# A change to a kernel

A Trainium2 kernel in Tile. Each change is traced through the code before it is run; then its result is given, and at the end why.

## The inputs

From the reference program:

~~~python
D_MODEL = 1024
BATCH = 1
SEQ = 256
DEPTH = 2
PLE_DIM = 256
D_FF = 2816
EPS = 1e-6
ROPE_THETA = 500000.0
ROPE_FRACTION = 4
NEG_BIG = -1e30
A_HEAD_DIM = 64
A_HEADS_PER_GROUP = 4
A_GROUPS = ((128, 1), (512, 4), (2048, 16))
A_HEADS = A_HEADS_PER_GROUP * len(A_GROUPS)
A_WIDTH = A_HEADS * A_HEAD_DIM
A_OUT = A_HEADS_PER_GROUP * A_HEAD_DIM
B_HEADS = 8
B_DK = 128
B_DV = 96
B_QK_WIDTH = B_HEADS * B_DK
B_WIDTH = B_HEADS * B_DV
B_CHUNK = 32
C_HEADS = 6
C_NOPE = 128
C_ROPE = 64
C_V = 128
C_Q_RANK = 384
C_KV_RANK = 256
C_ROPE_THETA = 10000.0
C_WIDTH = C_HEADS * C_V
C_QBLOCK = 128
N_BRANCHES = 3
IN_SIZES = (A_WIDTH, A_WIDTH, A_WIDTH, B_QK_WIDTH, B_QK_WIDTH, B_WIDTH, B_WIDTH, C_Q_RANK, C_KV_RANK, C_ROPE, N_BRANCHES * D_MODEL)
IN_WIDTH = sum(IN_SIZES)
kernel_name = 'hybrid_gated_parallel_mixer_trunk'
F32 = jnp.float32
_drawn_inputs = setup_inputs
def setup_inputs(seed: int = 0) -> dict:
    key = jax.random.key(seed)
    ks = jax.random.split(key, 32)
    L = DEPTH
    D = D_MODEL
    def w(k, shape, fan_in):
        return jax.random.normal(k, shape, F32) * fan_in ** -0.5
    def gain(k, shape):
        return 1.0 + 0.05 * jax.random.normal(k, shape, F32)
    return {
        'x': jax.random.normal(ks[0], (BATCH, SEQ, D), F32),
        'p': jax.random.normal(ks[1], (DEPTH, BATCH, SEQ, PLE_DIM), F32),
        'norm_ffn1': gain(ks[2], (L, D)),
        'w_ffn1_up': w(ks[3], (L, D, 2 * D_FF), D),
        'w_ffn1_down': w(ks[4], (L, D_FF, D), D_FF),
        'norm_mix': gain(ks[5], (L, D)),
        'w_in': w(ks[6], (L, D, IN_WIDTH), D),
        'b_lb_logits': 0.1 * jax.random.normal(ks[7], (L, B_QK_WIDTH), F32),
        'b_gnorm': gain(ks[8], (L, B_DV)),
        'c_q_norm': gain(ks[9], (L, C_Q_RANK)),
        'w_c_qb': w(ks[10], (L, C_Q_RANK, C_HEADS * (C_NOPE + C_ROPE)), C_Q_RANK),
        'c_kv_norm': gain(ks[11], (L, C_KV_RANK)),
        'w_c_kvb': w(ks[12], (L, C_KV_RANK, C_HEADS * (C_NOPE + C_V)), C_KV_RANK),
        'w_branch_a': w(ks[13], (L, A_OUT, D), A_OUT),
        'w_branch_b': w(ks[14], (L, B_WIDTH, D), B_WIDTH),
        'w_branch_c': w(ks[15], (L, C_WIDTH, D), C_WIDTH),
        'w_out': w(ks[16], (L, D, D), D),
        'norm_ffn2': gain(ks[17], (L, D)),
        'w_ffn2_up': w(ks[18], (L, D, 2 * D_FF), D),
        'w_ffn2_down': w(ks[19], (L, D_FF, D), D_FF),
        'norm_ple': gain(ks[20], (L, D)),
        'w_ple_gate': w(ks[21], (L, D, D), D),
        'w_ple_proj': w(ks[22], (L, PLE_DIM, D), PLE_DIM),
        'norm_final': gain(ks[23], (D,)),
    }
def setup_inputs(seed=0):
    import zlib
    import numpy as np
    out = dict(_drawn_inputs(seed))
    spreads = {}
    factors = {'b_gnorm': 2.72,
     'c_q_norm': 8.0,
     'c_kv_norm': 5.975,
     'norm_ple': 4.914,
     'b_lb_logits': 3.3}
    for name, (base, spread) in spreads.items():
        noise = np.random.default_rng([zlib.crc32(name.encode()), seed]).standard_normal(out[name].shape)
        drawn = base * np.exp(spread * noise) if base else spread * noise
        out[name] = jnp.asarray(drawn.astype(out[name].dtype))
    for name, factor in factors.items():
        out[name] = (out[name] * factor).astype(out[name].dtype)
    return out
~~~

## The kernel

This version passes the check below. Parts that the changes do not touch are left out, as marked.

~~~python
import numpy as np
import concourse.bacc as bacc
import concourse.bass as bass
import concourse.tile as tile
from concourse import mybir
from concourse.bass_utils import run_bass_kernel_spmd
F32 = mybir.dt.float32
F32R = mybir.dt.float32r
BF16 = mybir.dt.bfloat16
I32 = mybir.dt.int32
AF = mybir.ActivationFunctionType
OP = mybir.AluOpType
# ... lines 13 to 15 left out
NEG = -1e30
# ... lines 17 to 19 left out
A_SCALE = 64 ** -0.5
C_SCALE = 192 ** -0.5
# ... lines 22 to 27 stand in the diff
    ang = np.arange(SEQ, dtype=f)[:, None] * inv[None, :]
    c, s = np.cos(ang), np.sin(ang)
    t = np.stack([np.concatenate([c, c], 1), np.concatenate([-s, s], 1)], 1)
    return np.ascontiguousarray(t.reshape(2, 128, 2, dim).transpose(1, 0, 2, 3).reshape(128, -1), dtype=f)
def shape_consts():
# ... lines 33 to 39 left out
    mask_a = np.where(np.concatenate([ok_diag, ok_off], 1), f(0), f(NEG)).astype(f)
    mask_c = np.where(np.concatenate([d > -999, d >= 0], 1), f(0), f(NEG)).astype(f)
    reset = np.broadcast_to((np.arange(512) % 32 != 0).astype(f), (128, 512))
    cf = np.concatenate([np.eye(128, dtype=f), mask_a, mask_c, reset, rope_consts(16, 500000.0),
                         rope_consts(64, 10000.0)], 1)
    mask_b = ((i // 32 == j // 32) & (i <= j)).astype(np.int32)
# ... lines 46 to 51 stand in the diff
class Build:
# ... lines 53 to 58 stand in the diff
        raw = self.wraw.tile([128, 1024], F32, name="raw")
        nc.sync.dma_start(raw[:, :m].rearrange("p (k n) -> p k n", k=k), ap)
# ... lines 61 to 66 left out
        with self.tc.high_priority(offset=SPLIT_AHEAD):
# ... lines 68 to 72 left out
    def mm3(self, out, ah, al, bh, bl, start, stop):
        mm = self.nc.tensor.matmul
        mm(out, ah, bh, start=start, stop=False)
        mm(out, ah, bl, start=False, stop=False)
        mm(out, al, bh, start=False, stop=stop)
    def hl(self, h, l, src, gain=None):
        nc = self.nc
        if gain is None:
            nc.scalar.copy(h, src)
            nc.vector.tensor_tensor(l, src, h.bitcast(F32), op=OP.subtract)
        else:
            nc.scalar.activation(h, src, AF.Copy, scale=gain)
            nc.vector.scalar_tensor_tensor(l, src, gain, h.bitcast(F32), op0=OP.mult, op1=OP.subtract)
# ... lines 86 to 95 left out
        pt = self.pt.tile([128, 4, 128], F32, name="pt")
# ... lines 97 to 113 left out
        self.next = gcol
# ... lines 115 to 128 left out
        nc.scalar.activation(jk, xs, AF.Square, accum_out=self.ss[t][:, half:half + 1])
# ... lines 130 to 136 left out
    def ffn(self, wup, wdown, gcol_next, mid=None):
        nc = self.nc
        rstd = self.rstd
        acc = {}
        def down(b, d, hT, t, first, last):
            for half in range(2):
                if first:
                    acc[t, half] = self.acc.tile([128, 512], F32, name="acc", tag="acc")
# ... lines 145 to 150 left out
        def hid(pu, t):
            sg = self.tm.tile([128, 256], F32, name="sg", tag="tm")
            hd = self.tm.tile([128, 256], F32, name="hd", tag="tm")
# ... lines 154 to 166 left out
        for b in range(FB):
            pu = [self.pu.tile([128, 2, 256], F32, name="pu") for t in range(2)]
            us = []
            for q in range(4):
                raw = self.wraw.tile([128, 1024], F32, name="raw")
# ... lines 172 to 179 left out
            hh = self.fh.tile([128, 2, 256], F32R, name="fh")
            ll = self.fl.tile([128, 2, 256], F32R, name="fl")
# ... lines 182 to 188 left out
            if b < FB - 1:
# ... lines 190 to 193 left out
                pt = self.pt.tile([128, 2, 256], F32, name="pt")
                for t in range(2):
                    hid_t(pt, hds[t], t)
# ... lines 197 to 204 stand in the diff
                    pt = self.pt.tile([128, 2, 128], F32, name="pt")
                    for f in range(2):
                        nc.tensor.transpose(pt[:, f, :], hds[t][:, f * 128:(f + 1) * 128], self.ident)
                    self.hl(hh[:, :, t * 128:(t + 1) * 128], ll[:, :, t * 128:(t + 1) * 128], pt)
# ... lines 209 to 214 stand in the diff
        xh, xl = self.xth, self.xtl
        for half in range(2):
            us = [self.unit(self.rows(w, q * 256, 2, half * 512, 512), 2, 512) for q in range(4)]
            for t in range(2):
                ps = self.acc.tile([128, 512], F32, name="sq", tag="acc")
                for q in range(4):
                    for k in range(2):
                        kk = q * 2 + k
                        self.mm3(ps, xh[t][:, kk, :], xl[t][:, kk, :], us[q].h[:, k, :], us[q].l[:, k, :],
                                 q == 0 and k == 0, q == 3 and k == 1)
                consume(t, half, ps)
# ... lines 226 to 239 stand in the diff
            for t in range(2):
                ps = self.pu.tile([128, 512], F32, name="pu")
                for k in range(2):
                    self.mm3(ps, hh[:, k, t * 128:(t + 1) * 128], ll[:, k, t * 128:(t + 1) * 128],
# ... lines 244 to 257 left out
    def proj(self, w, c0, n, evac):
        us = [self.unit(self.rows(w, q * 256, 2, c0, n), 2, n) for q in range(4)]
        pu = [self.pu.tile([128, 512], F32, name="pu") for t in range(2)]
        for t in range(2):
            for q in range(4):
# ... lines 263 to 269 stand in the diff
        nc = self.nc
        h = r // 2
# ... lines 272 to 279 left out
    def softmax_part(self, P, ps, mask, m, init):
        self.nc.vector.tensor_tensor_reduce(P, ps, mask, 1.0, init, OP.add, OP.max, m)
    def branch_a_in(self, w):
        nc = self.nc
        rstd = self.rstd
        self.aqk = self.ar1.tile([128, 12, 256], F32, name="aqk", tag="ar1a")
        self.av = self.ar1.tile([128, 2, 768], F32, name="av", tag="ar1b")
        def qk(j):
            def f(t, ps):
# ... lines 289 to 294 stand in the diff
                nc.scalar.copy(self.aqk[:, 4 * j:4 * j + 4, t * 128:(t + 1) * 128], pt)
            return f
        def vv(c0, n):
            def f(t, ps):
                nc.scalar.activation(self.av[:, t, c0:c0 + n], ps, AF.Copy, scale=rstd[t])
# ... lines 300 to 355 stand in the diff
                nc.tensor.transpose(pt[:, k, t * 128:(t + 1) * 128], ya[:, t, k * 128:(k + 1) * 128], self.ident)
        hh = self.fh.tile([128, 2, 256], F32R, name="fh")
# ... lines 358 to 364 stand in the diff
        if True:
            ft, qt = {}, {}
            vB = self.ar2.tile([128, 2, 384], F32, name="vB", tag="vB")
            sgB = self.ar2.tile([128, 2, 384], F32, name="sgB", tag="sgB")
            sig, sgn = {}, {}
            self.bst = (qt, sig, sgn, vB, sgB)
# ... lines 371 to 378 stand in the diff
                        for t in range(2):
                            nc.tensor.transpose(pt[:, hh, t * 128:(t + 1) * 128],
                                                ft[t][:, (2 * pr + hh) * 128:(2 * pr + hh + 1) * 128], self.ident)
                    sig[pr] = self.ar2.tile([128, 2, 256], F32, name="sig", tag="sig", bufs=2)
# ... lines 383 to 388 stand in the diff
                    nc.scalar.activation(d[t], ps, AF.Copy, scale=rstd[t])
                return f
            def ev_v(t, ps):
                nc.scalar.activation(vB[:, t, :], ps, AF.Copy, scale=rstd[t])
            def ev_g(t, ps):
                nc.scalar.activation(sgB[:, t, :], ps, AF.Silu, scale=rstd[t])
                nc.gpsimd.tensor_tensor(sgB[:, t, :].rearrange("p (h d) -> p h d", h=4),
# ... lines 396 to 408 stand in the diff
        if True:
# ... lines 410 to 416 stand in the diff
                lf = sig[pr]
                for hh in range(2):
                    c = 8 * i + h0 + hh
                    nc.vector.tensor_scalar(lf[:, hh, :], lf[:, hh, :], self.oml[:, c:c + 1], self.lb[:, c:c + 1],
                                            op0=OP.mult, op1=OP.add)
# ... lines 422 to 437 left out
                ends = self.small.tile([128, 16], F32, name="ends", tag="ends")
                nc.vector.tensor_copy(ends, e3.rearrange("p (c l) -> p c l", l=32)[:, :, 31])
                for hh in range(2):
                    c = 8 * i + h0 + hh
                    s = slice(hh * 256, (hh + 1) * 256)
# ... lines 443 to 448 stand in the diff
                        nc.tensor.transpose(pt[:, (hh * 2 + t) * 128:(hh * 2 + t + 1) * 128],
# ... lines 450 to 455 stand in the diff
                at = self.at[pr]
                nc.vector.copy_predicated(at, self.mask_b[:, None, :].to_broadcast([128, 4, 128]), pa)
                pt = self.pt.tile([128, 4, 128], F32, name="pt")
                for n in range(4):
# ... lines 460 to 465 stand in the diff
                        r = slice(32 * c, 32 * c + 32)
                        for hh in range(2):
                            vc = (2 * pr + hh) * 96
                            mm(pU[c][:, hh * 2 + t, :], ke[r, hh * 2 + t, :], vB[r, t, vc:vc + 96],
                               start=True, stop=True)
                S = [self.ar2.tile([128, 7, 96], F32, name="S", tag="S", bufs=2) for hh in range(2)]
                for cc in range(7):
                    t, c = divmod(cc, 4)
                    for hh in range(2):
                        u = pU[c][:, hh * 2 + t, :]
                        if cc == 0:
                            nc.scalar.copy(S[hh][:, 0, :], u)
                        else:
                            nc.vector.scalar_tensor_tensor(S[hh][:, cc, :], S[hh][:, cc - 1, :],
                                                           ends[:, hh * 8 + cc:hh * 8 + cc + 1], u,
                                                           op0=OP.mult, op1=OP.add)
# ... lines 482 to 487 stand in the diff
                        mm(po[:, t, hh, :], at[:, hh * 2 + t, :], vB[:, t, vc:vc + 96], start=False, stop=False,
                           skip_group_check=True)
                    for cc in range(1, 8):
                        t, c = divmod(cc, 4)
                        mm(po[32 * c:32 * c + 32, t, hh, :], e3[:, hh * 256 + cc * 32:hh * 256 + cc * 32 + 32],
# ... lines 493 to 497 left out
                nc.vector.tensor_reduce(s4, sq[:, :384].rearrange("p (a d) -> p a d", d=96), axis=AX.X, op=OP.add)
                r4 = self.small.tile([128, 4], F32, name="r4", tag="r4")
                self.rsqrt(r4, s4, 96, 4)
                yv = ybt[:, :, pr * 192:(pr + 1) * 192].rearrange("p t (h d) -> p t h d", h=2)
                nc.vector.tensor_tensor(yv, po, r4.rearrange("p (t h) -> p t h", t=2).unsqueeze(3)
# ... lines 503 to 509 stand in the diff
                    yb.append((self.fh.tile([128, 2, 256], F32R, name="fh"),
                               self.fl.tile([128, 2, 256], F32R, name="fl")))
                pt = self.pt.tile([128, 256], F32, name="pt")
# ... lines 513 to 519 stand in the diff
        vh, vl, qha, qla, qhb, qlb = [self.gt.tile([128, 2, 256], F32R, name=n, tag="gt")
                                      for n in ("ckh", "ckl", "cqh", "cql", "cqh2", "cql2")]
        qh = [qha[:, 0, :], qha[:, 1, :], qhb[:, 0, :]]
        ql = [qla[:, 0, :], qla[:, 1, :], qlb[:, 0, :]]
        vh = [vh[:, 0, :], vh[:, 1, :]]
        vl = [vl[:, 0, :], vl[:, 1, :]]
        kpeT = self.ar1.tile([128, 256], F32, name="kpeT", tag="kpeT")
        gq, gk = self.g_cq + 3 * i, self.g_ckv + 2 * i
        def norm_t(src, n, gc, dh, dl, t):
            jk = self.tmt("jk")
            ss = self.small.tile([128, 1], F32, name="ssc", tag="s1")
            nc.scalar.activation(jk[:, :n], src, AF.Square, accum_out=ss)
# ... lines 532 to 537 stand in the diff
            for k in range(n // 128):
                s = slice(t * 128, (t + 1) * 128)
                self.hl(dh[k][:, s], dl[k][:, s], pt[:, k, :], gain=self.gains[:, gc + k:gc + k + 1])
# ... lines 541 to 560 stand in the diff
        knT = self.ar1.tile([128, 6, 256], F32, name="knT", tag="ar1b")
        qpe = [self.tmt("qpe") for t in range(2)]
        for hd in range(6):
            u = self.unit(self.rows(self.a["w_c_qb"][i], 0, 3, hd * 192, 192), 3, 192)
            pu = self.pu.tile([128, 512], F32, name="pu")
            for k in range(3):
                self.mm3(pu[:, 0:256], u.h[:, k, 0:128], u.l[:, k, 0:128], qh[k], ql[k], k == 0, k == 2)
            for t in range(2):
                s = slice(t * 128, (t + 1) * 128)
# ... lines 570 to 586 stand in the diff
            ul = u.l.rearrange("p k (h s d) -> p k h s d", h=2, s=2)
            pu = self.pu.tile([128, 2, 256], F32, name="pu")
            for hh in range(2):
                for k in range(2):
# ... lines 591 to 643 stand in the diff
        gt = {}
        def ev(t, ps):
            gt[t] = self.gt.tile([128, 512], F32, name="gt", tag="gt")
            nc.scalar.activation(gt[t], ps, AF.Sigmoid, scale=rstd[t])
        self.proj(self.a["w_in"][i], OFF_GATE + br * 1024 + half * 512, 512, ev)
        return gt
    def gated(self, br, y, wb, half, gt):
        nc = self.nc
# ... lines 652 to 662 stand in the diff
            else:
                nc.vector.tensor_tensor(gt[t], ps, gt[t], op=OP.mult)
                nc.vector.tensor_tensor(m, m, gt[t], op=OP.add)
    def mixer(self, i, gcol_next):
# ... lines 667 to 715 stand in the diff
        for half in range(2):
            for t in range(2):
                self.to_xt(self.merged[:, t, :], t, half, None)
        def consume(t, half, ps):
            xs = self.x[:, t, half * 512:(half + 1) * 512]
            nc.vector.tensor_tensor(xs, xs, ps, op=OP.add)
            self.norm_after(t, half)
        self.norm_begin_early(gcol_next)
# ... lines 724 to 737 stand in the diff
        self.rope_a = take(64).rearrange("p (t s d) -> p t s d", t=2, s=2)
# ... lines 739 to 757 stand in the diff
        self.gnorm = self.const.tile([128, 2, 96], F32, name="gnorm")
        bg = a["b_gnorm"]
        nc.gpsimd.dma_start(self.gnorm, bass.AP(tensor=bg.tensor, offset=bg.offset, ap=[[0, 128], [96, 2], [1, 96]]))
        self.at = []
        for n in range(2):
            at = self.const.tile([128, 4, 128], F32, name=f"at{n}")
# ... lines 764 to 773 left out
        tt = nc.vector.tensor_tensor
        tt(m, l0, l1, op=OP.max)
# ... lines 776 to 781 left out
        tt(e[:, 8:16], e[:, 8:16], m, op=OP.mult)
        tt(self.lb[:, 0:8], e[:, 0:8], e[:, 0:8], op=OP.subtract)
        tt(e[:, 8:16], e[:, 0:8], e[:, 8:16], op=OP.add)
        tt(self.lb[:, 8:16], e[:, 8:16], e[:, 0:8], op=OP.subtract)
        nc.vector.tensor_scalar(self.oml, self.lb, -1.0, 1.0, op0=OP.mult, op1=OP.add)
# ... lines 787 to 794 stand in the diff
        for t in range(2):
# ... lines 796 to 801 stand in the diff
            self.ffn(a["w_ffn2_up"][i], a["w_ffn2_down"][i], cols["norm_ple"] + 8 * i, mid=lambda: self.ple_proj(i))
            self.ple(i, cols["norm_ffn1"] + 8 if i + 1 < DEPTH else None)
# ... lines 804 to 817 left out
        for n, bufs in POOLS.items():
            pools[n] = es.enter_context(tc.tile_pool(name=n, bufs=bufs))
        for n, bufs in (("pu", 2), ("pt", 2), ("acc", 4)):
            pools[n] = es.enter_context(tc.tile_pool(name=n, bufs=bufs, space=bass.MemoryType.PSUM))
        Build(nc, tc, aps, pools).program(out)
def declare(nc, arrays):
    aps = {n: nc.dram_tensor(f"in_{n}_dram", a.shape, mybir.dt.from_np(a.dtype), kind="ExternalInput").ap()
           for n, a in arrays.items()}
    out = nc.dram_tensor("out_0_dram", (SEQ, DM), F32, kind="ExternalOutput").ap()
    return aps, out
def kernel(**inputs):
    arrays = {n: np.ascontiguousarray(inputs[n]) for n in INPUTS}
# ... lines 830 to 835 stand in the diff
    build(nc, aps, out)
    r = run_bass_kernel_spmd(nc, [{f"in_{n}_dram": a for n, a in arrays.items()}], core_ids=[0])
    return r.results[0]["out_0_dram"].reshape(1, SEQ, DM)
~~~

## The check

Each version is built for the chip and then run in the instruction-level simulator with its race detector on. The run must end, and the outputs must be finite and agree with the reference within bounds. A version can fail by a data race, a semaphore race, a deadlock, NaN or inf, wrong values, a read of memory that it has not written, or a refusal by the build. The simulator fills memory that was never written with NaN and refuses most reads of bytes that still belong to an earlier tile. Tile gives a tile its slot at its first write; tiles of one tag take their slots in the order in which the code first writes them, while other ready work may be reordered; a deadlock over slots is found when the kernel is built. The race detector takes semaphore waits and drains, with what follows from them, as order. Queue order serves between TensorE's matmuls and transposes, except in the row-tile case below; on another engine it does not order a compute instruction's write after an earlier compute instruction's read, whatever the distance. It also counts as data races, when nothing orders them, two engines on one PSUM bank and 32-partition quadrant, reads included; two matmuls from different row tiles of one tiling mode into one bank and quadrant; and two Pool instructions in which different Q7 cores both read or both write the same 16 partitions, the cores being counted from each operand's start partition. A wait on an engine's compute instruction covers its earlier compute instructions. Most reads of SBUF or PSUM bytes last written under another tensor's name are refused, padding included.

## Change 1, to the kernel above

~~~diff
--- before.py
+++ after.py
@@ -22,6 +22,7 @@
 INPUTS = ["x", "p", "norm_ffn1", "w_ffn1_up", "w_ffn1_down", "norm_mix", "w_in", "b_lb_logits", "b_gnorm",
           "c_q_norm", "w_c_qb", "c_kv_norm", "w_c_kvb", "w_branch_a", "w_branch_b", "w_branch_c", "w_out",
           "norm_ffn2", "w_ffn2_up", "w_ffn2_down", "norm_ple", "w_ple_gate", "w_ple_proj", "norm_final"]
+GAINS = ["norm_ffn1", "norm_mix", "norm_ffn2", "norm_ple", "b_lb_logits", "c_q_norm", "c_kv_norm"]
 def rope_consts(dim, theta):
     f = np.float32
     inv = (f(1.0) / (f(theta) ** (np.arange(0, dim, 2, dtype=f) / f(dim)))).astype(f)
@@ -46,6 +47,7 @@
     return np.ascontiguousarray(cf, dtype=f), np.ascontiguousarray(mask_b)
 CONST_W = 128 + 768 + 256 + 512 + 64 + 256
 SPLIT_AHEAD = 0
+MAX_ACTIVE = 2
 class Unit:
     def __init__(self, h, l):
         self.h, self.l = h, l
@@ -53,6 +55,42 @@
     def __init__(self, nc, tc, a, pools):
         self.nc, self.tc, self.a = nc, tc, a
         self.__dict__.update(pools)
+        self.clock, self.seq = 0.0, 0
+        self.active, self.queue, self.busy = [], [], 0
+    def spawn(self, gen, queued=False):
+        self.seq += 1
+        self.active.append([self.clock, self.seq, gen, queued])
+        self.advance()
+    def enqueue(self, gen):
+        self.queue.append(gen)
+        self.refill()
+    def refill(self):
+        while self.queue and self.busy < MAX_ACTIVE:
+            self.busy += 1
+            self.spawn(self.queue.pop(0), True)
+    def step(self, task):
+        d = next(task[2], None)
+        if d is None:
+            self.active.remove(task)
+            if task[3]:
+                self.busy -= 1
+                self.refill()
+        else:
+            task[0] = max(self.clock, task[0]) + d
+    def advance(self):
+        while True:
+            due = [t for t in self.active if t[0] <= self.clock]
+            if not due:
+                return
+            self.step(min(due, key=lambda t: (t[0], t[1])))
+    def tick(self, us):
+        self.clock += us
+        self.advance()
+    def until(self, ready):
+        while not ready():
+            t = min(self.active, key=lambda t: (t[0], t[1]))
+            self.clock = max(self.clock, t[0])
+            self.advance()
     def unit(self, ap, k, n):
         nc = self.nc
         m = k * n
@@ -197,8 +235,6 @@
                 self.hl(hh, ll, pt)
             else:
                 d0 = down_units(b - 1)
-                if mid is not None:
-                    mid()
                 self.norm_begin(gcol_next)
                 d1 = None
                 for t in range(2):
@@ -209,6 +245,8 @@
                     down(b - 1, d0, prev, t, False, False)
                     d1 = d1 or down_units(b)
                     down(b, d1, (hh, ll), t, False, True)
+                    if t == 1 and mid is not None:
+                        mid()
                     finish(t)
             prev = (hh, ll)
     def square_linear(self, w, consume):
@@ -226,14 +264,10 @@
     def ple_proj(self, i):
         nc = self.nc
         pin = self.tm.tile([128, 2, 256], F32, name="pin", tag="tm")
-        nc.scalar.dma_start(pin, self.a["p"][i].rearrange("(t p) c -> p t c", p=128))
-        pt = self.pt.tile([128, 2, 256], F32, name="pt")
-        for t in range(2):
-            for k in range(2):
-                nc.tensor.transpose(pt[:, k, t * 128:(t + 1) * 128], pin[:, t, k * 128:(k + 1) * 128], self.ident)
+        nc.sync.dma_start(pin, self.a["p"][i].rearrange("(k p) t -> p k t", p=128))
         hh = self.fh.tile([128, 2, 256], F32R, name="fh")
         ll = self.fl.tile([128, 2, 256], F32R, name="fl")
-        self.hl(hh, ll, pt)
+        self.hl(hh, ll, pin)
         self.pp = self.act.tile([128, 2, 1024], F32, name="pp", tag="merged")
         for half in range(2):
             u = self.unit(self.rows(self.a["w_ple_proj"][i], 0, 2, half * 512, 512), 2, 512)
@@ -263,7 +297,12 @@
                 for k in range(2):
                     self.xmm(pu[t][:, :n], t, q * 2 + k, us[q].h[:, k, :], us[q].l[:, k, :],
                              q == 0 and k == 0, q == 3 and k == 1)
-            evac(t, pu[t][:, :n])
+                if q < 3:
+                    self.tick(n / 400.0)
+            g = evac(t, pu[t][:, :n])
+            if g is not None:
+                self.spawn(g)
+            self.tick(n / 400.0)
     def tmt(self, name):
         return self.tm.tile([128, 512], F32, name=name, tag="tm")
     def rope(self, v, heads, cs, t, r):
@@ -289,6 +328,7 @@
                 tt = self.tmt("aq")
                 nc.scalar.activation(tt, ps, AF.Copy, scale=rstd[t])
                 self.rope(tt.rearrange("p (h d) -> p h d", h=8), 8, self.rope_a, t, 16)
+                yield 3.0
                 pt = self.pt.tile([128, 4, 128], F32, name="pt")
                 for k in range(4):
                     nc.tensor.transpose(pt[:, k, :], tt[:, k * 128:(k + 1) * 128], self.ident)
@@ -300,56 +340,64 @@
             return f
         for j in range(3):
             self.proj(w, j * 512, 512, qk(j))
-            yield
         self.proj(w, 1536, 512, vv(0, 512))
-        yield
         self.proj(w, 2048, 256, vv(512, 256))
-        yield
-    def branch_a(self):
+    def branch_a(self, j):
         nc = self.nc
         mm = nc.tensor.matmul
-        ya = self.tm.tile([128, 2, 256], F32, name="ya", tag="tm")
-        for j in range(4):
-            po = self.acc.tile([128, 2, 64], F32, name="po", tag="acc")
-            st = self.small.tile([128, 8], F32, name="sta", tag="sta")
-            PTs = []
-            for n, (qt, kb) in enumerate(((0, 0), (1, 0), (1, 1))):
-                ps = self.acc.tile([128, 3, 128], F32, name="psa", tag="acc")
-                for g in range(3):
-                    h = 4 * g + j
-                    r = slice((h % 2) * 64, (h % 2) * 64 + 64)
-                    mm(ps[:, g, :], self.aqk[r, h // 2, qt * 128:(qt + 1) * 128],
-                       self.aqk[r, 6 + h // 2, kb * 128:(kb + 1) * 128], start=True, stop=True)
-                P = self.pp_.tile([128, 384], F32, name="P", tag="P", bufs=3)
-                init = NEG if n < 2 else st[:, 1:2]
-                self.softmax_part(P, ps.rearrange("p g k -> p (g k)"), self.mask_a[:, 0 if qt == kb else 1, :],
-                                  st[:, n:n + 1], init)
-                PTs.append(P)
-            nc.vector.tensor_scalar(st[:, 3:6], st[:, 0:3], -A_SCALE, None, op0=OP.mult)
-            sm = self.small.tile([128, 6], F32, name="sma", tag="sma")
-            for n in range(3):
-                P = PTs[n]
-                b = 3 if n == 0 else 5
-                nc.scalar.activation(P, P, AF.Exp, bias=st[:, b:b + 1], scale=A_SCALE, accum_out=sm[:, n:n + 1])
-            nc.vector.tensor_tensor(sm[:, 1:2], sm[:, 1:2], sm[:, 2:3], op=OP.add)
-            nc.vector.reciprocal(sm[:, 3:5], sm[:, 0:2])
-            for n, (qt, kb) in enumerate(((0, 0), (1, 0), (1, 1))):
-                pt = self.pt.tile([128, 3, 128], F32, name="pt")
-                for g in range(3):
-                    nc.tensor.transpose(pt[:, g, :], PTs[n][:, g * 128:(g + 1) * 128], self.ident)
-                PT = self.pp_.tile([128, 3, 128], F32, name="PT", tag="PT", bufs=2)
-                if n == 1:
-                    nc.vector.tensor_copy(PT, pt)
-                else:
-                    nc.scalar.copy(PT, pt)
-                for g in range(3):
-                    h = 4 * g + j
-                    mm(po[:, qt, :], PT[:, g, :], self.av[:, kb, h * 64:(h + 1) * 64],
-                       start=(g == 0 and n < 2), stop=(g == 2 and n != 1))
-            for qt in range(2):
-                nc.vector.tensor_scalar(ya[:, qt, j * 64:(j + 1) * 64], po[:, qt, :], sm[:, 3 + qt:4 + qt], None,
-                                        op0=OP.mult)
-            yield
+        if j == 0:
+            self.yat = self.fh.tile([128, 2, 256], F32, name="ya", tag="fh")
+            self.ya = None
+        ya = self.yat
+        tiles = ((0, 0), (1, 0), (1, 1))
+        st = self.small.tile([128, 8], F32, name="sta", tag="sta")
+        PTs = []
+        for n, (qt, kb) in enumerate(tiles):
+            ps = self.acc.tile([128, 3, 128], F32, name="psa", tag="acc")
+            for g in range(3):
+                h = 4 * g + j
+                r = slice((h % 2) * 64, (h % 2) * 64 + 64)
+                mm(ps[:, g, :], self.aqk[r, h // 2, qt * 128:(qt + 1) * 128],
+                   self.aqk[r, 6 + h // 2, kb * 128:(kb + 1) * 128], start=True, stop=True)
+            P = self.pp_.tile([128, 384], F32, name="P", tag="P", bufs=3)
+            init = NEG if n < 2 else st[:, 1:2]
+            self.softmax_part(P, ps.rearrange("p g k -> p (g k)"), self.mask_a[:, 0 if qt == kb else 1, :],
+                              st[:, n:n + 1], init)
+            PTs.append(P)
+        nc.vector.tensor_scalar(st[:, 3:6], st[:, 0:3], -A_SCALE, None, op0=OP.mult)
+        sm = self.small.tile([128, 6], F32, name="sma", tag="sma")
+        for n in range(3):
+            P = PTs[n]
+            b = 3 if n == 0 else 5
+            nc.scalar.activation(P, P, AF.Exp, bias=st[:, b:b + 1], scale=A_SCALE, accum_out=sm[:, n:n + 1])
+        nc.vector.tensor_tensor(sm[:, 1:2], sm[:, 1:2], sm[:, 2:3], op=OP.add)
+        nc.vector.reciprocal(sm[:, 3:5], sm[:, 0:2])
+        yield 5.0
+        po = self.acc.tile([128, 2, 64], F32, name="po", tag="acc")
+        def pv(n):
+            qt, kb = tiles[n]
+            for g in range(3):
+                h = 4 * g + j
+                mm(po[:, qt, :], PTt[n][:, g, :], self.av[:, kb, h * 64:(h + 1) * 64],
+                   start=(g == 0 and n < 2), stop=(g == 2 and n != 1))
+        PTt = {}
+        for n in range(3):
+            pt = self.pt.tile([128, 3, 128], F32, name="pt")
+            for g in range(3):
+                nc.tensor.transpose(pt[:, g, :], PTs[n][:, g * 128:(g + 1) * 128], self.ident)
+            PTt[n] = self.pp_.tile([128, 3, 128], F32, name="PT", tag="PT", bufs=2)
+            if n == 1:
+                nc.vector.tensor_copy(PTt[n], pt)
+            else:
+                nc.scalar.copy(PTt[n], pt)
+            yield 1.3
+            pv(n)
+        for qt in range(2):
+            nc.vector.tensor_scalar(ya[:, qt, j * 64:(j + 1) * 64], po[:, qt, :], sm[:, 3 + qt:4 + qt], None,
+                                    op0=OP.mult)
+        if j < 3:
+            return
+        yield 2.0
         pt = self.pt.tile([128, 2, 256], F32, name="pt")
         for t in range(2):
             for k in range(2):
@@ -358,7 +406,6 @@
         ll = self.fl.tile([128, 2, 256], F32R, name="fl")
         self.hl(hh, ll, pt)
         self.ya = [(hh, ll)]
-        yield
     def branch_b_in(self, w, i, hp):
         nc = self.nc
         rstd = self.rstd
@@ -371,8 +418,9 @@
             def ev_f(t, ps):
                 ft[t] = self.tmt("bf")
                 nc.scalar.activation(ft[t], ps, AF.Copy, scale=rstd[t])
-                if t == 0:
-                    return
+                return rest() if t else None
+            def rest():
+                yield 1.3
                 for pr in range(2):
                     pt = self.pt.tile([128, 2, 256], F32, name="pt")
                     for hh in range(2):
@@ -383,6 +431,7 @@
                     sgn[pr] = self.ar2.tile([128, 2, 256], F32, name="sgn", tag="sgn", bufs=2)
                     nc.scalar.activation(sig[pr], pt, AF.Sigmoid)
                     nc.scalar.activation(sgn[pr], pt, AF.Sigmoid, scale=-1.0)
+                    yield 1.3
             def keep(d, nm):
                 def f(t, ps):
                     d[t] = self.ar2.tile([128, 512], F32, name=nm, tag=nm, bufs=2)
@@ -396,13 +445,9 @@
                                         sgB[:, t, :].rearrange("p (h d) -> p h d", h=4),
                                         self.gnorm[:, i, :].unsqueeze(1).to_broadcast([128, 4, 96]), op=OP.mult)
             self.proj(w, OFF_BF + 512 * hp, 512, ev_f)
-            yield
             self.proj(w, OFF_BG + 384 * hp, 384, ev_g)
-            yield
             self.proj(w, OFF_BQ + 512 * hp, 512, keep(qt, "bq"))
-            yield
             self.proj(w, OFF_BI + 384 * hp, 384, ev_v)
-            yield
     def branch_b(self, i, hp):
         nc = self.nc
         mm = nc.tensor.matmul
@@ -410,7 +455,7 @@
             qt, sig, sgn, vB, sgB = self.bst
             ybt = self.ar2.tile([128, 2, 384], F32, name="ybt", tag="ybt")
             if hp == 0:
-                self.yb = []
+                self.yb, self.yb_done = [], 0
             yb = self.yb
             for pr in range(2):
                 h0 = 4 * hp + 2 * pr
@@ -443,6 +488,7 @@
                     for e in (e2, e4):
                         nc.vector.scalar_tensor_tensor(e[:, s], sgn[pr][:, hh, :], self.oml[:, c:c + 1], e[:, s],
                                                        op0=OP.mult, op1=OP.mult)
+                yield 7.0
                 pt = self.pt.tile([128, 512], F32, name="pt")
                 for hh in range(2):
                     for t in range(2):
@@ -450,6 +496,7 @@
                                             qt[t][:, (2 * pr + hh) * 128:(2 * pr + hh + 1) * 128], self.ident)
                 nc.vector.tensor_tensor(e1, e1, pt, op=OP.mult)
                 nc.vector.tensor_tensor(e3, e3, pt, op=OP.mult)
+                yield 2.6
                 pa = self.acc.tile([128, 4, 128], F32, name="pa", tag="acc")
                 for n in range(4):
                     mm(pa[:, n, :], e2[:, n * 128:(n + 1) * 128], e1[:, n * 128:(n + 1) * 128], start=True, stop=True)
@@ -460,6 +507,7 @@
                     nc.tensor.transpose(pt[:, n, :], e4[:, n * 128:(n + 1) * 128], self.ident)
                 ke = self.ar2.tile([128, 4, 128], F32, name="ke", tag="ke")
                 nc.scalar.copy(ke, pt)
+                yield 2.0
                 pU = [self.acc.tile([128, 4, 96], F32, name="pU", tag="acc") for c in range(4)]
                 for t in range(2):
                     for c in range(4 - t):
@@ -482,6 +530,7 @@
                 po = self.acc.tile([128, 2, 2, 96], F32, name="pob", tag="acc")
                 mm(po.rearrange("p t h d -> p (t h d)"), self.zero[:, 0:128], self.zero, start=True, stop=False,
                    skip_group_check=True)
+                yield 2.6
                 for hh in range(2):
                     vc = (2 * pr + hh) * 96
                     for t in range(2):
@@ -503,7 +552,7 @@
                                         .to_broadcast([128, 2, 2, 96]), op=OP.mult)
                 nc.vector.tensor_tensor(yv, yv, sgB[:, :, pr * 192:(pr + 1) * 192]
                                         .rearrange("p t (h d) -> p t h d", h=2), op=OP.mult)
-                yield
+                yield 3.0
             for j in range(3):
                 f = 3 * hp + j
                 if f % 2 == 0:
@@ -513,7 +562,7 @@
                 for t in range(2):
                     nc.tensor.transpose(pt[:, t * 128:(t + 1) * 128], ybt[:, t, j * 128:(j + 1) * 128], self.ident)
                 self.hl(yb[-1][0][:, f % 2, :], yb[-1][1][:, f % 2, :], pt)
-            yield
+            self.yb_done += 1
     def branch_c_in(self, w, i):
         nc = self.nc
         rstd = self.rstd
@@ -532,6 +581,7 @@
             r = self.small.tile([128, 1], F32, name="rc", tag="rc")
             self.rsqrt(r, ss, n, 1)
             nc.vector.tensor_scalar(src, src, r, None, op0=OP.mult)
+            yield 4.0
             pt = self.pt.tile([128, 4, 128], F32, name="pt")
             for k in range(n // 128):
                 nc.tensor.transpose(pt[:, k, :], src[:, k * 128:(k + 1) * 128], self.ident)
@@ -541,20 +591,26 @@
         def ev_q(t, ps):
             tt = self.tmt("cq")
             nc.scalar.activation(tt[:, :384], ps, AF.Copy, scale=rstd[t])
-            norm_t(tt[:, :384], 384, gq, qh, ql, t)
+            return norm_t(tt[:, :384], 384, gq, qh, ql, t)
         def ev_kv(t, ps):
             tt = self.tmt("ckv")
             nc.scalar.activation(tt[:, :320], ps, AF.Copy, scale=rstd[t])
             self.rope(tt[:, 256:320].unsqueeze(1), 1, self.rope_c, t, 64)
             nc.vector.tensor_copy(tt[:, 320:384], tt[:, 256:320])
-            pt = self.pt.tile([128, 128], F32, name="pt")
-            nc.tensor.transpose(pt, tt[:, 256:384], self.ident)
-            nc.scalar.copy(kpeT[:, t * 128:(t + 1) * 128], pt)
-            norm_t(tt[:, :256], 256, gk, vh, vl, t)
+            def g():
+                yield from norm_t(tt[:, :256], 256, gk, vh, vl, t)
+                pt = self.pt.tile([128, 128], F32, name="pt")
+                nc.tensor.transpose(pt, tt[:, 256:384], self.ident)
+                nc.scalar.copy(kpeT[:, t * 128:(t + 1) * 128], pt)
+                self.ckv_done += 1
+            return g()
+        self.ckv_done = 0
         self.proj(w, OFF_CQ, 384, ev_q)
-        yield
         self.proj(w, OFF_CKV, 320, ev_kv)
-        yield
+        self.cst = (qh, ql, vh, vl, kpeT)
+    def branch_c_mid(self, i):
+        nc = self.nc
+        qh, ql, vh, vl, kpeT = self.cst
         big = self.ar1.tile([128, 12, 256], F32, name="cbig", tag="ar1a")
         qnT = big[:, 0:6, :]
         vC = big[:, 6:12, :].rearrange("p (t a) b -> p t (a b)", t=2)
@@ -570,17 +626,20 @@
                 for k in range(3):
                     self.mm3(pu[:, 256 + t * 64:320 + t * 64], qh[k][:, s], ql[k][:, s],
                              u.h[:, k, 128:192], u.l[:, k, 128:192], k == 0, k == 2)
+            self.tick(1.3)
             nc.scalar.copy(qnT[:, hd, :], pu[:, 0:256])
             for t in range(2):
                 nc.vector.tensor_copy(qpe[t][:, hd * 64:(hd + 1) * 64], pu[:, 256 + t * 64:320 + t * 64])
         qpeT = self.ar1.tile([128, 3, 256], F32, name="qpeT", tag="qpeT")
-        for t in range(2):
+        def pe(t):
             self.rope(qpe[t][:, :384].rearrange("p (h d) -> p h d", h=6), 6, self.rope_c, t, 64)
+            yield 3.0
             pt = self.pt.tile([128, 3, 128], F32, name="pt")
             for k in range(3):
                 nc.tensor.transpose(pt[:, k, :], qpe[t][:, k * 128:(k + 1) * 128], self.ident)
             nc.scalar.copy(qpeT[:, :, t * 128:(t + 1) * 128], pt)
-        yield
+        for t in range(2):
+            self.spawn(pe(t))
         for h2 in range(3):
             u = self.unit(self.rows(self.a["w_c_kvb"][i], 0, 2, h2 * 512, 512), 2, 512)
             uh = u.h.rearrange("p k (h s d) -> p k h s d", h=2, s=2)
@@ -591,53 +650,56 @@
                     self.mm3(pu[:, hh, :], uh[:, k, hh, 0, :], ul[:, k, hh, 0, :], vh[k], vl[k],
                              k == 0, k == 1)
             nc.scalar.copy(knT[:, 2 * h2:2 * h2 + 2, :], pu)
+            self.tick(1.3)
             pu = self.pu.tile([128, 2, 2, 128], F32, name="pu")
             for t in range(2):
                 s = slice(t * 128, (t + 1) * 128)
                 for k in range(2):
                     self.mm3(pu[:, t], vh[k][:, s], vl[k][:, s], uh[:, k, :, 1, :], ul[:, k, :, 1, :], k == 0, k == 1)
             nc.vector.tensor_copy(vC[:, :, h2 * 256:(h2 + 1) * 256], pu.rearrange("p t h d -> p t (h d)"))
-        self.cst = (qnT, knT, qpeT, kpeT, vC)
-        yield
-    def branch_c(self, i):
+            self.tick(1.3)
+        self.cat = (qnT, knT, qpeT, kpeT, vC)
+        self.yc, self.yc_done = [], 0
+    def branch_c(self, hd):
         nc = self.nc
         mm = nc.tensor.matmul
-        qnT, knT, qpeT, kpeT, vC = self.cst
-        yc = self.yc = []
-        for hd in range(6):
-            r = slice((hd % 2) * 64, (hd % 2) * 64 + 64)
-            ps = self.acc.tile([128, 384], F32, name="psc", tag="acc")
-            P = self.pp_.tile([128, 384], F32, name="P", tag="P", bufs=3)
-            st = self.small.tile([128, 8], F32, name="stc", tag="stc")
-            for qt in range(2):
-                o = ps[:, qt * 128:128 + qt * 256]
-                mm(o, qnT[:, hd, qt * 128:(qt + 1) * 128], knT[:, hd, 0:128 * (qt + 1)], start=True, stop=False)
-                mm(o, qpeT[r, hd // 2, qt * 128:(qt + 1) * 128], kpeT[r, 0:128 * (qt + 1)], start=False, stop=True)
-                self.softmax_part(P[:, qt * 128:128 + qt * 256], o, self.mask_c[:, 128 - 128 * qt:256],
-                                  st[:, qt:qt + 1], NEG)
-            nc.vector.tensor_scalar(st[:, 2:4], st[:, 0:2], -C_SCALE, None, op0=OP.mult)
-            for qt in range(2):
-                s = slice(qt * 128, 128 + qt * 256)
-                nc.scalar.activation(P[:, s], P[:, s], AF.Exp, bias=st[:, 2 + qt:3 + qt], scale=C_SCALE,
-                                     accum_out=st[:, 4 + qt:5 + qt])
-            nc.vector.reciprocal(st[:, 6:8], st[:, 4:6])
-            for qt in range(2):
-                s = slice(qt * 128, 128 + qt * 256)
-                nc.vector.tensor_scalar(P[:, s], P[:, s], st[:, 6 + qt:7 + qt], None, op0=OP.mult)
-            pt = self.pt.tile([128, 3, 128], F32, name="pt")
-            for n in range(3):
-                nc.tensor.transpose(pt[:, n, :], P[:, n * 128:(n + 1) * 128], self.ident)
-            PT = self.pp_.tile([128, 3, 128], F32, name="PT", tag="PT", bufs=2)
-            nc.scalar.copy(PT, pt)
-            po = self.acc.tile([128, 256], F32, name="poc", tag="acc")
-            mm(po, vC[:, 0, hd * 128:(hd + 1) * 128], PT[:, 0:2, :].rearrange("p a b -> p (a b)"),
-               start=True, stop=False, skip_group_check=True)
-            mm(po[:, 128:256], vC[:, 1, hd * 128:(hd + 1) * 128], PT[:, 2, :], start=False, stop=True,
-               skip_group_check=True)
-            if hd % 2 == 0:
-                yc.append((self.fh.tile([128, 2, 256], F32R, name="fh"), self.fl.tile([128, 2, 256], F32R, name="fl")))
-            self.hl(yc[-1][0][:, hd % 2, :], yc[-1][1][:, hd % 2, :], po)
-            yield
+        qnT, knT, qpeT, kpeT, vC = self.cat
+        yc = self.yc
+        r = slice((hd % 2) * 64, (hd % 2) * 64 + 64)
+        ps = self.acc.tile([128, 384], F32, name="psc", tag="acc")
+        P = self.pp_.tile([128, 384], F32, name="P", tag="P", bufs=3)
+        st = self.small.tile([128, 8], F32, name="stc", tag="stc")
+        for qt in range(2):
+            o = ps[:, qt * 128:128 + qt * 256]
+            mm(o, qnT[:, hd, qt * 128:(qt + 1) * 128], knT[:, hd, 0:128 * (qt + 1)], start=True, stop=False)
+            mm(o, qpeT[r, hd // 2, qt * 128:(qt + 1) * 128], kpeT[r, 0:128 * (qt + 1)], start=False, stop=True)
+            self.softmax_part(P[:, qt * 128:128 + qt * 256], o, self.mask_c[:, 128 - 128 * qt:256],
+                              st[:, qt:qt + 1], NEG)
+        nc.vector.tensor_scalar(st[:, 2:4], st[:, 0:2], -C_SCALE, None, op0=OP.mult)
+        for qt in range(2):
+            s = slice(qt * 128, 128 + qt * 256)
+            nc.scalar.activation(P[:, s], P[:, s], AF.Exp, bias=st[:, 2 + qt:3 + qt], scale=C_SCALE,
+                                 accum_out=st[:, 4 + qt:5 + qt])
+        nc.vector.reciprocal(st[:, 6:8], st[:, 4:6])
+        for qt in range(2):
+            s = slice(qt * 128, 128 + qt * 256)
+            nc.vector.tensor_scalar(P[:, s], P[:, s], st[:, 6 + qt:7 + qt], None, op0=OP.mult)
+        yield 4.0
+        pt = self.pt.tile([128, 3, 128], F32, name="pt")
+        for n in range(3):
+            nc.tensor.transpose(pt[:, n, :], P[:, n * 128:(n + 1) * 128], self.ident)
+        PT = self.pp_.tile([128, 3, 128], F32, name="PT", tag="PT", bufs=2)
+        nc.scalar.copy(PT, pt)
+        yield 1.3
+        po = self.acc.tile([128, 256], F32, name="poc", tag="acc")
+        mm(po, vC[:, 0, hd * 128:(hd + 1) * 128], PT[:, 0:2, :].rearrange("p a b -> p (a b)"),
+           start=True, stop=False, skip_group_check=True)
+        mm(po[:, 128:256], vC[:, 1, hd * 128:(hd + 1) * 128], PT[:, 2, :], start=False, stop=True,
+           skip_group_check=True)
+        if hd % 2 == 0:
+            yc.append((self.fh.tile([128, 2, 256], F32R, name="fh"), self.fl.tile([128, 2, 256], F32R, name="fl")))
+        self.hl(yc[hd // 2][0][:, hd % 2, :], yc[hd // 2][1][:, hd % 2, :], po)
+        self.yc_done += 1
     def gate(self, i, br, half):
         nc = self.nc
         rstd = self.rstd
@@ -652,11 +714,13 @@
         us = [self.unit(self.rows(wb, q * 256, 2, half * 512, 512), 2, 512) for q in range(len(y))]
         for t in range(2):
             ps = self.pu.tile([128, 512], F32, name="pu")
+            self.tick(1.3)
             for q, (yh, yl) in enumerate(y):
                 for k in range(2):
                     s = slice(t * 128, (t + 1) * 128)
                     self.mm3(ps, yh[:, k, s], yl[:, k, s], us[q].h[:, k, :], us[q].l[:, k, :],
                              q == 0 and k == 0, q == len(y) - 1 and k == 1)
+                self.tick(1.3)
             m = self.merged[:, t, half * 512:(half + 1) * 512]
             if br == 0:
                 nc.vector.tensor_tensor(m, ps, gt[t], op=OP.mult)
@@ -667,49 +731,30 @@
         nc = self.nc
         w = self.a["w_in"][i]
         wa, wb, wc = self.a["w_branch_a"][i], self.a["w_branch_b"][i], self.a["w_branch_c"][i]
-        def run(g, n=1):
-            for _ in range(n):
-                next(g, None)
-        bi0, bi1 = self.branch_b_in(w, i, 0), self.branch_b_in(w, i, 1)
-        ai, at = self.branch_a_in(w), self.branch_a()
-        ci, ct = self.branch_c_in(w, i), self.branch_c(i)
-        run(bi0, 4)
-        b0 = self.branch_b(i, 0)
-        run(ai)
-        run(b0)
-        run(ai)
-        run(b0)
-        run(ai)
-        run(b0)
-        run(ai, 3)
-        run(ci, 2)
-        for _ in range(4):
-            run(bi1)
-            run(at)
-        b1 = self.branch_b(i, 1)
-        run(at)
+        self.branch_b_in(w, i, 0)
+        self.enqueue(self.branch_b(i, 0))
+        self.branch_a_in(w)
+        for j in range(4):
+            self.enqueue(self.branch_a(j))
+        self.branch_c_in(w, i)
+        self.branch_b_in(w, i, 1)
+        self.enqueue(self.branch_b(i, 1))
+        self.until(lambda: self.ckv_done == 2 and self.ya is not None)
         self.merged = self.act.tile([128, 2, 1024], F32, name="merged", tag="merged")
-        run(ci, 1)
-        run(b1)
-        run(ci, 1)
-        g = self.gate(i, 0, 0)
-        self.gated(0, self.ya, wa, 0, g)
-        run(b1)
-        g = self.gate(i, 0, 1)
-        self.gated(0, self.ya, wa, 1, g)
-        run(b1)
-        g = self.gate(i, 1, 0)
-        run(ct, 1)
-        self.gated(1, self.yb, wb, 0, g)
-        run(ct, 1)
-        g = self.gate(i, 1, 1)
-        run(ct, 1)
-        self.gated(1, self.yb, wb, 1, g)
-        run(ct, 1)
+        self.branch_c_mid(i)
+        for half in range(2):
+            g = self.gate(i, 0, half)
+            self.gated(0, self.ya, wa, half, g)
+        for hd in range(6):
+            self.enqueue(self.branch_c(hd))
+        g0 = self.gate(i, 1, 0)
+        g1 = self.gate(i, 1, 1)
+        self.until(lambda: self.yb_done == 2)
+        self.gated(1, self.yb, wb, 0, g0)
+        self.gated(1, self.yb, wb, 1, g1)
         g0 = self.gate(i, 2, 0)
-        run(ct, 1)
         g1 = self.gate(i, 2, 1)
-        run(ct, 2)
+        self.until(lambda: self.yc_done == 6)
         self.gated(2, self.yc, wc, 0, g0)
         self.gated(2, self.yc, wc, 1, g1)
         self.new_xt()
@@ -724,14 +769,13 @@
         self.square_linear(self.a["w_out"][i], consume)
     def constants(self):
         nc, a = self.nc, self.a
-        cf = self.const.tile([128, CONST_W], F32, name="cf")
-        nc.scalar.dma_start(cf, a["const_f"])
+        cf = self.const.tile([128, CONST_W - 128], F32, name="cf")
+        self.load_consts = lambda: nc.sync.dma_start(cf, a["const_f"][:, 128:])
         o = 0
         def take(n):
             nonlocal o
             o += n
             return cf[:, o - n:o]
-        self.ident = take(128)
         self.mask_a = take(768).rearrange("p (a k) -> p a k", a=2)
         self.mask_c = take(256)
         self.reset = take(512)
@@ -739,19 +783,9 @@
         self.rope_c = take(256).rearrange("p (t s d) -> p t s d", t=2, s=2)
         self.mask_b = self.const.tile([128, 128], I32, name="mask_b")
         nc.gpsimd.dma_start(self.mask_b, a["const_i"])
-        g = self.tmt("gin")[:, :128]
-        r = 0
-        cols = {}
-        for name in ("norm_ffn1", "norm_mix", "norm_ffn2", "norm_ple", "b_lb_logits", "c_q_norm", "c_kv_norm"):
-            n = a[name].shape[0] * a[name].shape[1] // 128
-            nc.scalar.dma_start(g[r:r + n, :], a[name].rearrange("l (k p) -> (l k) p", p=128))
-            cols[name] = r
-            r += n
-        pt = self.pt.tile([128, 128], F32, name="pt")
-        nc.tensor.transpose(pt[:, :r], g[:r, :], self.ident[:r, :r])
-        self.gains = self.const.tile([128, 128], F32, name="gains")
-        nc.vector.tensor_copy(self.gains[:, :r], pt[:, :r])
-        self.cols = cols
+        self.gains = self.const.tile([128, 90], F32, name="gains")
+        nc.scalar.dma_start(self.gains, a["gains"])
+        self.cols = cols = dict(zip(GAINS, (0, 16, 32, 48, 64, 80, 86)))
         self.g_cq, self.g_ckv = cols["c_q_norm"], cols["c_kv_norm"]
         self.mhalf = self.const.tile([128, 4], F32, name="mhalf")
         nc.vector.memset(self.mhalf, -0.5)
@@ -787,8 +821,12 @@
     def program(self, out):
         nc, a = self.nc, self.a
         self.x = self.act.tile([128, 2, 1024], F32, name="x", tag="x")
+        self.ident = self.const.tile([128, 128], F32, name="ident")
+        nc.scalar.dma_start(self.ident, a["const_f"][:, 0:128])
         for t in range(2):
-            nc.gpsimd.dma_start(self.x[:, t, :], a["x"][t * 128:(t + 1) * 128, :])
+            for half in range(2):
+                s = slice(half * 512, (half + 1) * 512)
+                nc.sync.dma_start(self.x[:, t, s], a["x"][t * 128:(t + 1) * 128, s])
         self.constants()
         cols = self.cols
         self.norm_begin(cols["norm_ffn1"])
@@ -796,6 +834,7 @@
             for half in range(2):
                 self.norm_half(t, half)
             self.norm_finish(t)
+        self.load_consts()
         for i in range(DEPTH):
             self.ffn(a["w_ffn1_up"][i], a["w_ffn1_down"][i], cols["norm_mix"] + 8 * i)
             self.mixer(i, cols["norm_ffn2"] + 8 * i)
@@ -830,6 +869,8 @@
     arrays["x"] = arrays["x"].reshape(SEQ, DM)
     arrays["p"] = arrays["p"].reshape(DEPTH, SEQ, PLE)
     arrays["norm_final"] = arrays["norm_final"].reshape(1, DM)
+    arrays["p"] = np.ascontiguousarray(arrays["p"].transpose(0, 2, 1))
+    arrays["gains"] = np.ascontiguousarray(np.concatenate([arrays.pop(n).reshape(-1, 128) for n in GAINS], 0).T)
     arrays["const_f"], arrays["const_i"] = shape_consts()
     nc = bacc.Bacc("TRN2", target_bir_lowering=False, num_devices=1)
     aps, out = declare(nc, arrays)
~~~

### Trace

1. The main hunks, in order.
- `GAINS` and `MAX_ACTIVE = 2` are added.
- `Build` gets a clock, an `active` list and a `queue`. `enqueue` starts a generator while `busy < MAX_ACTIVE`; `tick`, `spawn` and `until` advance generators at build time.
- `ffn`: `mid()` moves to after the last `down` of t=1.
- `ple_proj`: `pin` (tag `tm`) is loaded already transposed; its PE transposes go.
- `proj`: ticks of n/400 and spawned evacuations.
- `qk`: `yield 3.0` before its `pt`.
- `branch_a(j)`: one generator per head column. `ya` moves to tag `fh`; tiles `psa`/`po` in tag `acc`, `P` bufs=3, `PT` bufs=2, `pt`; yields of 5.0, 1.3 and 2.0.
- `branch_b`: yields 7.0, 2.6, 2.0, 2.6, 3.0 and a counter `yb_done`.
- `branch_c_in/mid/c`: split, with `ckv_done` and `yc_done`.
- `gated`, `mixer`: ticks, new order.
- Constants: `ident` and `gains` become own tiles; `cf` loses 128 columns and loads later.
- `program` and `kernel`: DMA of x in halves; host-side `p` transpose and `gains`.

2. Host layouts. `p` becomes (DEPTH, 256 ple, 256 seq), and `"(k p) t -> p k t"` puts ple on partitions, which is what `pt[:, k, tokens]` held. The gains rows are 2*1024/128 = 16 each for four norms and for `b_lb_logits`, then 2*384/128 = 6, then 2*256/128 = 4: 90 in all. Starts 0, 16, 32, 48, 64, 80, 86 agree with the tuple. The `[128, 90]` tile matches the transposed array.

3. Constants. `CONST_W - 128` with `const_f[:, 128:]` keeps the take order, since `take(128)` for ident is removed. Is any piece of `cf` read in the trace before `load_consts()`? The printed norm phase before it uses ident and gains; mask, reset and rope are used in `mixer`, later. `ident` is loaded before the norms. No read precedes its writer in the printed lines.

4. Scheduler mechanics. `step` calls `next(task[2], None)`. A finished task is removed, and only a queued one lowers `busy`. `refill` inside `step` nests `advance`, but the finished generator is not re-entered. `qk(j)` is now a generator function; `proj` spawns the result and its first segment is traced at once, because its time equals the clock. Evacuators returning None are skipped. The mechanics hold.

5. Timing of `branch_b(i, 0)`. It is enqueued after `branch_b_in`, at relative time 0, with `busy` 0 → 1. `branch_a_in` then runs four 512-wide projections: 8 ticks of 1.28 each, 32 ticks = 40.96; then one 256-wide: 8 ticks of 0.64, ending at 46.08.
First pair: 7.0 → 6 ticks, 2.6 → 3, 2.0 → 2, 2.6 → 3, 3.0 → 3, sum 17. Second pair: due at ticks 23, 26, 28, 31; at tick 31 (39.68) it yields 3.0, due 42.68. The ticks 41.6, 42.24, 42.88 follow, so it ends at 42.88. The generator is finished before 46.08 and `busy` is 0.

6. `for j in range(4): self.enqueue(self.branch_a(j))` at clock 46.08. j=0: `busy` becomes 1 and the generator is traced to `yield 5.0`. j=1: `busy` becomes 2 and it too is traced to `yield 5.0`, at the same clock. j=2 and j=3 stay queued.
Traced so far, tag `acc`: psa0, psa1, psa2 (j=0), psa3, psa4, psa5 (j=1). Tag `P`: P0, P1, P2 (j=0), P3, P4, P5 (j=1). The line is `tag="P", bufs=3`, so P3, P4 and P5 need the slots of P0, P1 and P2.

7. Later segments. Both tasks are due at 51.08; `min` by (time, seq) takes j=0 first. j=0 traces po and `pt` n=0 and yields 1.3; j=1 traces po and `pt` n=0; then j=0 n=1, j=1 n=1, j=0 n=2, j=1 n=2. The `pt` tiles of these two tasks are therefore first written in code order: a0.n0, a1.n0, a0.n1, a1.n1, a0.n2, a1.n2, with other spawned `pt` users possibly between.

8. Is waiting for a P slot harmless, since other ready work may be reordered? P3 needs P0 free: its last accessor is a0.n0's transposes, which are first in the `pt` order. That closes. psa3 is then evacuated and P3 is written.
P4 needs P1 free. P1's last reader is a0.n1's `nc.tensor.transpose(pt[:, g, :], PTs[n][...])`, the first write of the third `pt` of the list. It must come after a1.n0's first write.

9. Does a1.n0's transpose need P4 or P5? It reads P3 after `activation(P, P, AF.Exp, bias=st[:, b:b + 1], ...)`. That bias comes from `tensor_scalar(st[:, 3:6], st[:, 0:3], -A_SCALE, ...)`, which reads all three maxima. The maxima st[:,1:2] and st[:,2:3] are outputs of the `softmax_part` calls that write P4 and P5. So a1.n0 needs P4 and P5 written.
The circle: a1.n0's pt ← exp of P3 ← st[:, 3:6] ← write of P5 ← slot of P2 ← a0.n2's transposes ← `pt` first-write order ← a1.n0's pt. P4 and a0.n1 close a smaller circle the same way.

10. Could reordering break it? a0.n1's transposes could only run first by writing their `pt` ahead of a1.n0's, which the per-tag order forbids; two `pt` slots being free does not help. No unseen pool size enters, since P's `bufs=3` is printed. The former `branch_a` finished all transposes of head column j before tracing P of j+1, so P's slots were freed by work earlier in the code.

11. Is `acc` also involved? psa0 to psa2 drain; psa3 to psa5 plus j=0's po make four, so j=0's po finds a slot. `acc` alone would not block.

12. Other places, briefly. `PT` bufs=2: each task holds one across its yield, and `pv(n)` is traced before the next PT; two tasks fit. `bq` bufs=2: branch_b(0) is fully traced before `branch_b_in(…, 1)` starts. `branch_c_mid` reads `qh`: `ev_q`'s generators are spawned before `ev_kv`'s with the same 4.0 delay, so they finish before `ckv_done == 2`. `ya` under tag `fh` adds a live tile there; the size of pool `fh` is left out.

13. Weighing. No race or wrong value stands out in the printed lines. The slot circle over tags `P` and `pt` is certain on every schedule, in layer 0, and is met while Tile allocates slots. The forecast is a deadlock found when the kernel is built.

Verdict before the run: it deadlocks (chance of passing: 4 in 100).

### Result

The version deadlocked.

~~~text
DeadlockException: Deadlock detected!
Tile P_2797 (needed by I-2798, InstCustomDveAnt from kernel.py::320) is waiting for a slot of tag 'P' (without tag= or offset=, a tile's tag is its name) of pool 'pp_' (bufs=3); all of that tag's slots are held by P_2771, P_2777, P_2791.
Tile h_3782 (needed by I-3784, InstTensorCopy from kernel.py::106) is waiting for a slot of tag 'h' (without tag= or offset=, a tile's tag is its name) of pool 'wh' (bufs=5); all of that tag's slots are held by h_3597, h_3634, h_3671, h_3708, h_3745.
Tile raw_4024 (needed by I-4025, InstDMACopy from kernel.py::98) is waiting for a slot of tag 'raw' (without tag= or offset=, a tile's tag is its name) of pool 'wraw' (bufs=4); all of that tag's slots are held by raw_3780, raw_3835, raw_3882, raw_3962.
If the tiles on a line above must be live at the same time, raise bufs= for their tag or give some of them another tag.
  line 877, in kernel: build(nc, aps, out)
  line 855, in build: with tile.TileContext(nc) as tc, ExitStack() as es:
~~~

## Trying a fix

Steps 8 and 9 found this, in the smaller circle. Counting ids back from P_2797 makes it P4; the holders P_2771, P_2777 and P_2791 are P1, P2 and P3. Tag 'P' has bufs=3, so only one head column may hold it. The h and raw lines follow.

~~~diff
--- before.py
+++ after.py
@@ -735,6 +735,5 @@
         self.enqueue(self.branch_b(i, 0))
         self.branch_a_in(w)
-        for j in range(4):
-            self.enqueue(self.branch_a(j))
+        self.enqueue(d for j in range(4) for d in self.branch_a(j))
         self.branch_c_in(w, i)
         self.branch_b_in(w, i, 1)
~~~

One queued generator now walks the four columns, so three P tiles suffice and no SBUF is added. Recounted ticks put the last column's po release at 94.08, before branch_b(i, 1) starts at 96.00, so its four pU tiles meet no live po; `until` then waits to 96.08 for ya. Branch_b should end before branch_c starts. Left-out pool sizes, chiefly fh and tm, and the moved constants remain the risk; a pass is likely. Chance of passing: 80 in 100.

The patched version passed the check.

The run confirms that three `P` slots serve four columns walked in turn; it was not run on a chip. The patch cures the fault for the check and gives up the overlap of two head columns. "only one head column may hold it" is false: `P_2791` is the second column's; the slots fit one column's three tiles. The clock times and the left-out `fh` and `tm` sizes were not tested apart. The `pU` tiles still rely on tick counts.

## Why change 1 failed

The deciding rule is in the check's text: tiles of one tag are first written in the order in which the code writes them, so a later `pt` tile cannot overtake an earlier one to free a `P` slot. Before the change, `branch_a` traced all transposes of one head column ahead of the next column's `P` tiles, and that order kept three slots enough.

On a chip. The build stops while the instructions are being ordered, so no program exists and nothing reaches a chip.

The trace in hindsight. The forecast was right. One detail of step 1 is false, without effect on the forecast: `gains` already had its own tile, of 128 columns, and the change only narrows it to 90 and loads it directly. Steps 6 and 9 decided it, and the circle reported is the smaller one. Step 8's claim that P3 gets its slot is confirmed by the holders. Step 5's recount holds: 17 ticks, then 23, 26, 28, 31, with an end at 42.88 before 46.08, so both places were free for `branch_a`. Step 12 left the size of pool `fh` open, on a left-out line; the message does not mention that pool, and the patched version passed with `ya` still under tag `fh`. The waits on `h` and `raw` were not foreseen.

To carry over. When a change interleaves copies of a routine that holds several tiles of one tag, list the first writes of each tag in the new code order. Then check whether the instruction that frees a slot must first write a tile that stands, in the order of its own tag, behind a tile whose first write waits, directly or through other work, for that slot.
